# A change to a kernel

A Trainium2 kernel in Tile. Each change is traced through the code before it is run; then its result is given, and at the end why.

## The inputs

From the reference program:

~~~python
D_MODEL = 1024
BATCH = 1
SEQ = 256
DEPTH = 1
HEAD_DIM = 64
BLOCK = 128
DIL_PATTERNS = ((128, 1), (512, 4), (2048, 16))
N_DIL_GROUPS = 3
DIL_HEADS_PER_GROUP = 8
DIL_HEADS = N_DIL_GROUPS * DIL_HEADS_PER_GROUP
DIL_WIDTH = DIL_HEADS * HEAD_DIM
DIL_MERGED = DIL_HEADS_PER_GROUP * HEAD_DIM
SWA_WINDOW = 128
SWA_Q_HEADS = 16
SWA_KV_HEADS = 2
SWA_Q_WIDTH = SWA_Q_HEADS * HEAD_DIM
SWA_KV_WIDTH = SWA_KV_HEADS * HEAD_DIM
IN_WIDTHS = (DIL_WIDTH, DIL_WIDTH, DIL_WIDTH, SWA_Q_WIDTH, SWA_KV_WIDTH, SWA_KV_WIDTH, D_MODEL, D_MODEL)
IN_WIDTH = sum(IN_WIDTHS)
MOE_GROUPS = 4
EXPERTS_PER_GROUP = 8
N_EXPERTS = MOE_GROUPS * EXPERTS_PER_GROUP
TOP_K = 2
D_EXPERT = 512
RMS_EPS = 1e-6
kernel_name = 'hybrid_dilated_swa_sink_hiermoe_block'
_drawn_inputs = setup_inputs
def setup_inputs(seed: int = 0) -> dict:
    key = jax.random.key(seed)
    ks = jax.random.split(key, 20)
    f32 = jnp.float32
    def nrm(k, shape, fan_in):
        return jax.random.normal(k, shape, f32) * (fan_in ** -0.5)
    return {
        'x': jax.random.normal(ks[0], (BATCH, SEQ, D_MODEL), f32),
        'g_mix': 1.0 + 0.05 * jax.random.normal(ks[1], (DEPTH, D_MODEL), f32),
        'w_in': nrm(ks[2], (DEPTH, D_MODEL, IN_WIDTH), D_MODEL),
        'sinks': jax.random.normal(ks[3], (DEPTH, SWA_Q_HEADS), f32),
        'w_br_dil': nrm(ks[4], (DEPTH, DIL_MERGED, D_MODEL), DIL_MERGED),
        'w_br_swa': nrm(ks[5], (DEPTH, SWA_Q_WIDTH, D_MODEL), SWA_Q_WIDTH),
        'w_out': nrm(ks[6], (DEPTH, D_MODEL, D_MODEL), D_MODEL),
        'g_ffn': 1.0 + 0.05 * jax.random.normal(ks[7], (DEPTH, D_MODEL), f32),
        'w_group': nrm(ks[8], (DEPTH, D_MODEL, MOE_GROUPS), D_MODEL),
        'b_group': 0.01 * jax.random.normal(ks[9], (DEPTH, MOE_GROUPS), f32),
        'w_router': nrm(ks[10], (DEPTH, D_MODEL, N_EXPERTS), D_MODEL),
        'b_router': 0.01 * jax.random.normal(ks[11], (DEPTH, N_EXPERTS), f32),
        'w_e_gate': nrm(ks[12], (DEPTH, N_EXPERTS, D_MODEL, D_EXPERT), D_MODEL),
        'w_e_up': nrm(ks[13], (DEPTH, N_EXPERTS, D_MODEL, D_EXPERT), D_MODEL),
        'w_e_down': nrm(ks[14], (DEPTH, N_EXPERTS, D_EXPERT, D_MODEL), D_EXPERT),
        'g_final': 1.0 + 0.05 * jax.random.normal(ks[15], (D_MODEL,), f32),
    }
def setup_inputs(seed=0):
    import zlib
    import numpy as np
    out = dict(_drawn_inputs(seed))
    spreads = {}
    factors = {'b_group': 6.28, 'b_router': 3.94}
    for name, (base, spread) in spreads.items():
        noise = np.random.default_rng([zlib.crc32(name.encode()), seed]).standard_normal(out[name].shape)
        drawn = base * np.exp(spread * noise) if base else spread * noise
        out[name] = __import__('jax').numpy.asarray(drawn.astype(out[name].dtype))
    for name, factor in factors.items():
        out[name] = (out[name] * factor).astype(out[name].dtype)
    return out
~~~

## The kernel

This version passes the check below.

~~~python
from contextlib import ExitStack
import numpy as np
import concourse.bass as bass
import concourse.tile as tile
from concourse import mybir
from concourse._compat import with_exitstack
F32 = mybir.dt.float32
F32R = mybir.dt.float32r
I32 = mybir.dt.int32
U32 = mybir.dt.uint32
AF = mybir.ActivationFunctionType
ALU = mybir.AluOpType
AX = mybir.AxisListType
P = 128
T = 256
D = 1024
NT = T // P
NK = D // P
EPS = 1e-6
NE = 32
NG = 4
HID = 512
CAP = 32
REP = P // CAP
DIL_UNITS = (1, 4, 16)
DIL_BACK = (128, 128, 128)
O_QD, O_KD, O_VD, O_QS, O_KS, O_VS, O_GD, O_GS = 0, 1536, 3072, 4608, 5632, 5760, 5888, 6912
BIG = 1e30
NSLOT = 25
WARM = 6
RETIRE = ()
def _constants():
    p = np.arange(P)[:, None]
    c = np.arange(2 * P)[None, :]
    d0 = p - c[:, :P]
    d1 = p + P - c
    def dist(delta, unit, back, ratio):
        ok = (delta >= 0) & (delta % unit == 0) & (delta <= back * unit)
        return np.where(ok, delta * ratio, BIG)
    ratio = [2.0 ** (-8.0 * g / 3.0) for g in range(3)]
    cols = []
    for h in range(2):
        tok = 4 * (p % 64) + 2 * h + p // 64
        cols.append(dist(tok - (4 * (c % 64) + c // 64), DIL_UNITS[0], DIL_BACK[0], ratio[0]))
        for g in (1, 2):
            cols.append(dist(4 * (p % 64 - c[:, :64]), DIL_UNITS[g], DIL_BACK[g], ratio[g]))
    swa = [dist(d0, 1, 127, 1.0), dist(d1, 1, 127, 1.0)]
    big = np.concatenate(cols, axis=1)
    ident = np.eye(P)
    tri = (p < np.arange(P)[None, :]).astype(np.float64)
    ones = np.ones((P, P))
    count = np.tile(np.arange(1, CAP + 1)[None, :], (P, REP))
    eidx = np.tile(np.arange(NE)[None, :], (P, 1))
    gwt = np.tile(np.array([8.0, 4.0, 2.0, 1.0])[None, :], (P, 1))
    half = np.arange(P) // 64
    qd = np.stack([-0.125 / _sig_dil(2 * a + half) for a in range(4)], axis=1)
    qs = np.stack([-0.125 / _sig_swa(2 * a + half) for a in range(8)], axis=1)
    small = np.concatenate([ident, tri, ones, count, eidx, gwt, qd, qs] + swa, axis=1)
    return small.astype(np.float32), big.astype(np.float32)
def _sig_dil(i):
    return 2.0 ** (-(i + 1) / 3.0)
def _sig_swa(h):
    return 2.0 ** (-(h + 1) / 2.0)
C_ID, C_TRI, C_ONE, C_CNT, C_EIX, C_GWT, C_QD, C_QS, C_SWA = 0, 128, 256, 384, 512, 544, 548, 552, 560
C_SMALL = 944
C_BIG = 768
@with_exitstack
def tile_hybrid_block(
    ctx: ExitStack,
    tc: tile.TileContext,
    x, g_mix, w_in, sinks, w_br_dil, w_br_swa, w_out, g_ffn, w_group, b_group,
    w_router, b_router, w_e_gate, w_e_up, w_e_down, g_final, c_small, c_big, out,
):
    nc = tc.nc
    x, w_in, out = x[0], w_in[0], out[0]
    w_br_dil, w_br_swa, w_out = w_br_dil[0], w_br_swa[0], w_out[0]
    w_group, w_router = w_group[0], w_router[0]
    w_e_gate, w_e_up, w_e_down = w_e_gate[0], w_e_up[0], w_e_down[0]
    sb = ctx.enter_context(tc.tile_pool(name="sb", bufs=1))
    ps = ctx.enter_context(tc.tile_pool(name="ps", bufs=1, space=bass.MemoryType.PSUM))
    V, A, PE, SP = nc.vector, nc.scalar, nc.tensor, nc.sync
    def slot(i, shape, name, dt=F32):
        return sb.tile(shape, dt, tag=f"s{i}", name=name)
    quad = ps.tile([P, 4, 512], F32, tag="quad", name="quad")
    def bank(tag, shape, name):
        return ps.tile(shape, F32, tag=tag, name=name)
    def by_class(ap):
        return ap.rearrange("p (c j) -> p c j", c=4)
    def in_order(ap):
        return ap.rearrange("p (j c) -> p c j", c=4)
    x_rows = x.rearrange("(j c) d -> c j d", c=4)
    out_rows = out.rearrange("(j c) d -> c j d", c=4)
    def mm(o, lhsT, rhs, start, stop):
        return PE.matmul(o, lhsT, rhs, start=start, stop=stop, skip_group_check=True)
    xt = slot(0, [P, NT, D], "xt")
    cs = sb.tile([P, C_SMALL], F32, tag="cs", name="cs")
    ident = cs[:, C_ID:C_ID + P]
    grow = sb.tile([8, P], F32, tag="ct1", name="grow")
    frow = sb.tile([4, 2 * P], F32, tag="ct0", name="frow")
    SP.dma_start(xt[:, 0, :], x_rows[0:2])
    A.dma_start(ident, c_small[:, C_ID:C_ID + P])
    SP.dma_start(xt[:, 1, :], x_rows[2:4])
    A.dma_start(grow, g_mix[0].rearrange("(k p) -> k p", p=P))
    warm = sb.tile([P, 2], F32, tag="warm", name="warm")
    nc.gpsimd.memset(warm[:, 0:1], 1.0)
    nc.gpsimd.memset(warm[:, 1:2], EPS)
    eps = warm[:, 1:2]
    wout = sb.tile([P, 1], F32, tag="wout", name="wout")
    A.activation(wout, warm[:, 0:1], AF.Sqrt)
    spin = slot(24, [P, T], "spin")
    V.memset(spin[:, 0:T], 0.0)
    spun = bank("V", [P, 512], "spun")
    for _ in range(WARM):
        mm(spun[:, 0:T], spin[:, 0:P], spin[:, 0:T], True, True)
    class Stream:
        def __init__(self, items):
            self.items, self.tiles, self.n, self.free = items, {}, 0, [16, 17, 18, 19]
        def load(self):
            if self.n >= len(self.items):
                return
            src, k0, nk, c0, ncol = self.items[self.n]
            s = self.free.pop(0)
            t = slot(s, [P, 4, 512], f"w{self.n}")
            step = 2 if self.n == 0 else nk
            for j in range(0, nk, step):
                SP.dma_start(
                    t[:, j:j + step, :ncol],
                    src[(k0 + j) * P:(k0 + j + step) * P, c0:c0 + ncol].rearrange("(k p) c -> p k c", p=P),
                )
            self.tiles[self.n] = (t, s)
            self.n += 1
    units = []
    items = []
    def unit(src, nk, c0, ncol, kind, arg=None):
        first = len(items)
        for k0 in range(0, nk, 4):
            items.append((src, k0, min(4, nk - k0), c0, ncol))
        units.append(dict(first=first, nk=nk, ncol=ncol, kind=kind, arg=arg))
    for g in (1, 2, 0):
        unit(w_in, 8, O_QD + 512 * g, 512, "qd", g)
        unit(w_in, 8, O_KD + 512 * g, 512, "kd", g)
        unit(w_in, 8, O_VD + 512 * g, 512, "vd", g)
    unit(w_in, 8, O_KS, 256, "kvs")
    for j in range(2):
        unit(w_in, 8, O_QS + 512 * j, 512, "qs", j)
    for j in range(2):
        unit(w_in, 8, O_GD + 512 * j, 512, "gd", j)
    for j in range(2):
        unit(w_in, 8, O_GS + 512 * j, 512, "gs", j)
    for j in range(2):
        unit(w_br_dil, 4, 512 * j, 512, "brd", j)
    for j in range(2):
        unit(w_br_swa, 8, 512 * j, 512, "brs", j)
    for j in range(2):
        unit(w_out, 8, 512 * j, 512, "out", j)
    stream = Stream(items)
    for _ in range(4):
        stream.load()
    SP.dma_start(cs[:, P:], c_small[:, P:])
    SP.dma_start(frow, g_ffn[0].rearrange("(k c) -> k c", c=2 * P))
    cb = slot(9, [P, C_BIG], "cb")
    SP.dma_start(cb, c_big)
    sink = sb.tile([P, 16], F32, tag="sink", name="sink")
    SP.dma_start(sink, sinks[0:1, :].to_broadcast([P, 16]))
    wr = sb.tile([P, 4, 2, NG + NE], F32, tag="wr", name="wr")
    with nc.allow_non_contiguous_dma(reason="router weights: rows of 16 and 128 bytes, once"):
        for k2 in range(4):
            SP.dma_start(
                wr[:, k2, :, 0:NG], w_group[k2 * 256:(k2 + 1) * 256, :].rearrange("(p r) c -> p r c", r=2))
            SP.dma_start(
                wr[:, k2, :, NG:], w_router[k2 * 256:(k2 + 1) * 256, :].rearrange("(p r) c -> p r c", r=2))
    rb = sb.tile([P, NG + NE], F32, tag="rb", name="rb")
    SP.dma_start(rb[:, 0:NG], b_group[0:1, :].to_broadcast([P, NG]))
    SP.dma_start(rb[:, NG:], b_router[0:1, :].to_broadcast([P, NE]))
    conv_next = [0, 0]
    wtiles = {}
    wslot = {}
    def convert(order=lambda i: i):
        u, kp = conv_next
        if u >= len(units):
            return
        un = units[u]
        n, half = un["first"] + kp // 2, kp % 2
        while stream.n <= n:
            stream.load()
        raw, s = stream.tiles[n]
        nk = 2
        ncol = un["ncol"]
        w = slot(12 + convert.count % 4, [P, 2, 2, 512], f"wh{u}_{kp}", F32R)
        wslot[(u, kp)] = 12 + convert.count % 4
        convert.count += 1
        r = raw[:, 2 * half:2 * half + nk, :ncol]
        order(A.copy(w[:, 0, :, :ncol], r))
        order(V.tensor_tensor(
            out=w[:, 1, :, :ncol], in0=r, in1=w[:, 0, :, :ncol].bitcast(F32), op=ALU.subtract))
        wtiles[(u, kp)] = w
        last = kp == un["nk"] // 2 - 1
        if half == 1 or last:
            if stream.n < len(items) and n not in RETIRE:
                stream.free.append(s)
                stream.load()
            else:
                release(s)
        conv_next[:] = [u + 1, 0] if last else [u, kp + 1]
    convert.count = 0
    small = {}
    def sm(name, shape, dt=F32):
        return sb.tile(shape, dt, tag=name, name=name)
    def rstd_of(dst, ssq):
        A.activation(dst, ssq, AF.Sqrt, scale=1.0 / D, bias=eps)
        V.reciprocal(dst, dst)
    ht = slot(1, [P, NT, D], "ht")
    ssq = sm("ssq", [P, 2, 2])
    rs0 = sm("rs0", [P, 2])
    diag = sb.tile([P, 1024], F32, tag="PT", name="diag")
    hT_hi = slot(2, [P, NK, T], "hT_hi", F32R)
    hT_lo = slot(3, [P, NK, T], "hT_lo", F32R)
    pin = tc.keep_in_program_order
    gcol = sm("gcol", [P, 8])
    fcol = sm("fcol", [P, 4, 2])
    for t in range(NT):
        pin(A.activation(ht[:, t, 0:512], xt[:, t, 0:512], AF.Square, accum_out=ssq[:, t, 0:1]))
        pin(V.tensor_tensor_reduce(out=ht[:, t, 512:D], in0=xt[:, t, 512:D], in1=xt[:, t, 512:D], scale=1.0,
                                   scalar=0.0, op0=ALU.mult, op1=ALU.add, accum_out=ssq[:, t, 1:2]))
        if t == 1:
            gps = bank("A1", [P, 512], "gps")
            PE.transpose(gps[:, 0:8], grow, ident[0:8, 0:8])
            pin(V.tensor_copy(gcol, gps[:, 0:8]))
        pin(V.tensor_tensor(out=ssq[:, t, 0:1], in0=ssq[:, t, 0:1], in1=ssq[:, t, 1:2], op=ALU.add))
        rstd_of(rs0[:, t:t + 1], ssq[:, t, 0:1])
        pin(V.tensor_scalar(diag[:, t * P:(t + 1) * P], ident, rs0[:, t:t + 1], None, op0=ALU.mult))
    hps = [bank(b, [P, 512], f"hps{b}")[:, 0:T] for b in ("T", "V", "A0")] + [quad[:, k, 0:T] for k in range(4)]
    def turn(k):
        for t in range(NT):
            mm(hps[k][:, t * P:(t + 1) * P], xt[:, t, k * P:(k + 1) * P], diag[:, t * P:(t + 1) * P], True, True)
    for k in range(7):
        turn(k)
    for kq in range(4):
        convert(pin)
        for k in (2 * kq, 2 * kq + 1):
            pin(A.activation(hT_hi[:, k, :], hps[k], AF.Copy, scale=gcol[:, k:k + 1]))
            pin(V.scalar_tensor_tensor(
                out=hT_lo[:, k, :], in0=hps[k], scalar=gcol[:, k:k + 1],
                in1=hT_hi[:, k, :].bitcast(F32), op0=ALU.mult, op1=ALU.subtract))
            if k == 0:
                hps.append(bank("T", [P, 512], "hps7")[:, 0:T])
                turn(7)
    fps = bank("T", [P, 512], "fps")
    for r in range(2):
        PE.transpose(fps[:, 4 * r:4 + 4 * r], frow[:, r::2], ident[0:4, 0:4])
    V.tensor_copy(fcol.rearrange("p k r -> p r k"), fps[:, 0:8].rearrange("p (r k) -> p r k", r=2))
    qa = slot(4, [P, 2, 4, T], "qa", F32R)
    ka = slot(22, [P, 2, 4, T], "ka", F32R)
    kal = slot(21, [P, 4, T], "kal", F32R)
    qk = [None] + [slot(4 + g, [P, 2, 4, T], f"qk{g}") for g in (1, 2)]
    vd = [slot(7 + t, [P, 3, 512], f"v{t}") for t in range(NT)]
    kx = sb.tile([P, 2, T], F32R, tag="yh", name="kx")
    kxl = sb.tile([P, 2, T], F32R, tag="kxl", name="kxl")
    vst = sb.tile([P, 2, P], F32, tag="yl", name="vs")
    vs = [vst[:, t, :] for t in range(NT)]
    qs = [slot((10, 1)[b], [P, 8, T], f"qs{b}", F32R) for b in range(2)]
    yd = slot(11, [P, 2, 4, T], "yd", F32R)
    late = {}
    bankn = [0]
    def acc():
        bankn[0] ^= 1
        return bank(f"A{bankn[0]}", [P, 512], f"acc{acc.n}")
    acc.n = 0
    def three(o, a_hi, a_lo, b_hi, b_lo, start, stop):
        mm(o, a_hi, b_hi, start, False)
        mm(o, a_lo, b_hi, False, False)
        mm(o, a_hi, b_lo, False, stop)
    freed = []
    flip = [0]
    def copy_any(dst, src):
        flip[0] ^= 1
        if flip[0]:
            V.tensor_copy(dst, src)
        else:
            A.copy(dst, src)
    def evac(un, half, o):
        kind, arg = un["kind"], un["arg"]
        ov = o.rearrange("p (c t) -> p c t", c=2)
        if kind in ("gd", "gs"):
            c = 4 * arg + 2 * half
            copy_any(late[kind][:, c:c + 2, :], ov)
        elif kind == "kvs":
            vT = sb.tile([P, T], F32, tag="ct0", name="vT")
            for j in range(2):
                own = slice(64 * j, 64 * j + 64)
                for b in (j, 1 - j):
                    r = slice(64 * b, 64 * b + 64)
                    A.copy(in_order(kx[r, j, :]), by_class(ov[own, 0, :]))
                for b in range(2):
                    r = slice(64 * b, 64 * b + 64)
                    V.tensor_tensor(out=in_order(kxl[r, j, :]), in0=by_class(ov[own, 0, :]),
                                    in1=in_order(kx[own, j, :].bitcast(F32)), op=ALU.subtract)
            V.tensor_copy(in_order(vT), by_class(ov[:, 1, :]))
            tp = bank("T", [P, 512], "vsT")
            for t in range(NT):
                PE.transpose(tp[:, t * P:(t + 1) * P], vT[:, t * P:(t + 1) * P], ident)
            for t in range(NT):
                V.tensor_copy(vs[t], tp[:, t * P:(t + 1) * P])
        elif kind in ("qs", "qd"):
            for cc in range(2):
                c = 2 * half + cc
                src = ov[:, cc, :]
                if kind == "qd" and arg:
                    V.tensor_scalar(qk[arg][:, 0, c, :], src, cs[:, C_QD + c:C_QD + c + 1], None, op0=ALU.mult)
                    continue
                for b in range(2):
                    own, other = slice(64 * b, 64 * b + 64), slice(64 - 64 * b, 128 - 64 * b)
                    if kind == "qs":
                        j = C_QS + 4 * arg + c
                        hi, lo = (in_order(qs[b][r, 4 * arg + c, :]) for r in (own, other))
                        sv = by_class(src[own])
                    else:
                        j = C_QD + c
                        hi, lo = (qa[r, b, c, :] for r in (own, other))
                        sv = src[own]
                    A.activation(hi, sv, AF.Copy, scale=cs[own, j:j + 1])
                    V.scalar_tensor_tensor(out=lo, in0=sv, scalar=cs[own, j:j + 1], in1=hi.bitcast(F32),
                                           op0=ALU.mult, op1=ALU.subtract)
        elif kind == "kd" and arg == 0:
            c = slice(2 * half, 2 * half + 2)
            for b in range(2):
                own = slice(64 * b, 64 * b + 64)
                for r in (own, slice(64 - 64 * b, 128 - 64 * b)):
                    A.copy(ka[r, b, c, :], ov[own])
                V.tensor_tensor(out=kal[own, c, :], in0=ov[own], in1=ka[own, b, c, :].bitcast(F32), op=ALU.subtract)
        elif kind == "kd":
            A.copy(qk[arg][:, 1, 2 * half:2 * half + 2, :], ov)
        elif kind == "vd" and arg == 0:
            A.copy(vd[half][:, 0, :], o)
        elif kind == "vd":
            rows = slice(64 * (arg - 1), 64 * arg)
            A.copy(vd[half][rows, 1, :], o[0:64, :])
            V.tensor_copy(vd[half][rows, 2, :], o[64:128, :])
        elif kind == "brd":
            c = 4 * arg + 2 * half
            g = late["gd"][:, c:c + 2, :]
            V.tensor_tensor(out=g, in0=g, in1=ov, op=ALU.mult)
        elif kind == "brs":
            c = 4 * arg + 2 * half
            g = late["gs"][:, c:c + 2, :]
            V.tensor_tensor(out=g, in0=g, in1=ov, op=ALU.mult)
            V.tensor_tensor(out=g, in0=g, in1=late["gd"][:, c:c + 2, :], op=ALU.add)
            m_hi, m_lo = late["m_hi"], late["m_lo"]
            A.copy(m_hi[:, c:c + 2, :], g)
            V.tensor_tensor(out=m_lo[:, c:c + 2, :], in0=g, in1=m_hi[:, c:c + 2, :].bitcast(F32), op=ALU.subtract)
        elif kind == "out":
            for k in range(2):
                part = late["x"][:, half, 512 * arg + 256 * k:512 * arg + 256 * k + 256]
                V.tensor_tensor(out=part, in0=part, in1=o[:, 256 * k:256 * k + 256], op=ALU.add)
    def unit_steps(u):
        un = units[u]
        nkp = un["nk"] // 2
        kind = un["kind"]
        npass = 1 if kind == "kvs" else 2
        for half in range(npass):
            acc.n += 1
            o = acc()
            for kp in range(nkp):
                while (u, kp) not in wtiles:
                    convert()
                w = wtiles[(u, kp)]
                if kind in ("vd", "out"):
                    if kind == "vd":
                        a_hi, a_lo = hT_hi, hT_lo
                    else:
                        a_hi, a_lo = late["m_hi"], late["m_lo"]
                    for kk in range(2):
                        k = 2 * kp + kk
                        tt = slice(half * P, half * P + P)
                        three(o, a_hi[:, k, tt], a_lo[:, k, tt], w[:, 0, kk, :], w[:, 1, kk, :],
                              k == 0, k == un["nk"] - 1)
                else:
                    if kind == "brs":
                        b_hi, b_lo = late["ys_hi"], late["ys_lo"]
                    elif kind == "brd":
                        b_hi, b_lo = yd[:, 0], yd[:, 1]
                    else:
                        b_hi, b_lo = hT_hi, hT_lo
                    for cc in range(2):
                        c = 2 * half + cc if npass == 2 else cc
                        for kk in range(2):
                            k = 2 * kp + kk
                            three(o[:, cc * T:(cc + 1) * T], w[:, 0, kk, c * P:(c + 1) * P],
                                  w[:, 1, kk, c * P:(c + 1) * P], b_hi[:, k, :], b_lo[:, k, :],
                                  k == 0 and cc == 0, k == un["nk"] - 1)
                if half == npass - 1:
                    del wtiles[(u, kp)]
                    if conv_next[0] < len(units):
                        convert()
                    else:
                        freed.append(wslot[(u, kp)])
                if kp == nkp - 1:
                    evac(un, half, o)
                yield
    def softmax(pt_, parts, sinkcols=None):
        n = len(parts)
        nm = sb.tile([P, 4], F32, tag=f"nm{softmax.n % 2}", name=f"nm{softmax.n}")
        den = sb.tile([P, 4], F32, tag=f"den{softmax.n % 2}", name=f"den{softmax.n}")
        softmax.n += 1
        views = []
        c0 = 0
        for i, (s, dist, scale, init) in enumerate(parts):
            w = s.shape[-1]
            v = pt_[:, c0:c0 + w]
            c0 += w
            V.tensor_tensor_reduce(out=v, in0=s, in1=dist, scale=float(scale), scalar=init,
                                   op0=ALU.add, op1=ALU.min, accum_out=nm[:, i:i + 1])
            A.activation(v, v, AF.Exp, bias=nm[:, i:i + 1], scale=-1.0, accum_out=den[:, i:i + 1])
            views.append(v)
        if sinkcols is not None:
            es = sb.tile([P, 4], F32, tag="es", name=f"es{softmax.n}")
            V.tensor_tensor(out=es.rearrange("p (h q) -> p h q", h=2),
                            in0=nm.rearrange("p (h q) -> p h q", h=2),
                            in1=sinkcols.unsqueeze(2).to_broadcast([P, 2, 2]), op=ALU.add)
            A.activation(es, es, AF.Exp)
            V.tensor_tensor(out=den, in0=den, in1=es, op=ALU.add)
        V.reciprocal(den[:, 0:n], den[:, 0:n])
        for i, v in enumerate(views):
            V.tensor_scalar(v, v, den[:, i:i + 1], None, op0=ALU.mult)
    softmax.n = 0
    pps = slot(24, [P, 2, 768], "pps")
    nsink = sm("nsink", [P, 16])
    V.tensor_scalar(nsink, sink, -1.0, None, op0=ALU.mult)
    def swa_pair(a):
        kv = a // 4
        sc = quad[:, 2 * (a % 2):2 * (a % 2) + 2, :]
        for b in range(2):
            r = slice(64 * b, 64 * b + 64)
            for t in range(NT):
                q, o = qs[b][:, a, t * P:(t + 1) * P], sc[:, b, T * t:T * t + T]
                mm(o, q, kx[:, kv, :], True, False)
                mm(o, q[r], kxl[r, kv, :], False, True)
        pp = pps[:, a % 2, :]
        parts = []
        for b in range(2):
            h = 2 * a + b
            parts.append((sc[:, b, 0:P], cs[:, C_SWA:C_SWA + P], _sig_swa(h), nsink[:, h:h + 1]))
            parts.append((sc[:, b, T:2 * T], cs[:, C_SWA + P:C_SWA + P + T], _sig_swa(h), nsink[:, h:h + 1]))
        softmax(pp, parts, sink[:, 2 * a:2 * a + 2])
        yield
        pT = sb.tile([P, 768], F32, tag=("PT", "s23")[a % 2], name=f"spT{a}")
        for b in range(2):
            tp = bank("T", [P, 512], f"stp{a}_{b}")
            for j in range(3):
                PE.transpose(tp[:, j * P:(j + 1) * P], pp[:, 384 * b + j * P:384 * b + (j + 1) * P], ident)
            copy_any(pT[:, 384 * b:384 * b + 384], tp[:, 0:384])
            yield
        o = bank("V", [P, 512], f"spv{a}")
        for b in range(2):
            r = slice(64 * b, 64 * b + 64)
            mm(o[r, 0:T], vs[0][:, 64 * kv:64 * kv + 64], pT[:, 384 * b:384 * b + T], True, False)
        for b in range(2):
            r = slice(64 * b, 64 * b + 64)
            mm(o[r, P:T], vs[1][:, 64 * kv:64 * kv + 64], pT[:, 384 * b + T:384 * b + 384], False, True)
        ys_hi, ys_lo = late["ys_hi"], late["ys_lo"]
        hi, lo, on = by_class(ys_hi[:, a, :]), by_class(ys_lo[:, a, :]), in_order(o[:, 0:T])
        A.copy(hi, on)
        V.tensor_tensor(out=lo, in0=on, in1=hi.bitcast(F32), op=ALU.subtract)
        yield
    def dil_slot(i):
        a, b = i // 2, i % 2
        r = slice(64 * b, 64 * b + 64)
        sc = quad[:, 2 * (i % 2):2 * (i % 2) + 2, :]
        for h in range(2):
            q = qa[:, b, a, h * P:(h + 1) * P]
            mm(sc[:, h, 0:T], q, ka[:, b, a, :], True, False)
            mm(sc[:, h, 0:T], q[r], kal[r, a, :], False, True)
            for g in (1, 2):
                for cc in range(2):
                    cl = slice(P * h + 64 * cc, P * h + 64 * cc + 64)
                    mm(sc[64 * cc:64 * cc + 64, h, 192 + 64 * g:256 + 64 * g], qk[g][r, 0, a, cl], qk[g][r, 1, a, cl],
                       True, True)
        pp = pps[:, i % 2, :]
        softmax(pp, [(sc[:, h, 0:384], cb[:, 384 * h:384 * h + 384], _sig_dil(i), BIG) for h in range(2)])
        yield
        pT = sb.tile([P, 768], F32, tag=("PT", "s23")[i % 2], name=f"dpT{i}")
        for j in range(3):
            tp = bank("T", [P, 512], f"dtp{i}_{j}")
            for h in range(2):
                PE.transpose(tp[:, h * P:(h + 1) * P], pp[:, 384 * h + j * P:384 * h + (j + 1) * P], ident)
            copy_any(pT[:, T * j:T * j + T], tp[:, 0:T])
            yield
        if b == 0:
            late["dpv"] = bank("V", [P, 512], f"dpv{a}")
        o = late["dpv"]
        hc = slice(64 * i, 64 * i + 64)
        for t in range(NT):
            mm(o[r, 0:T], vd[t][:, 0, hc], pT[:, T * t:T * t + T], t == 0, False)
        for c in range(4):
            mm(o[r, 64 * c:64 * c + 64], vd[c // 2][:, 1 + c % 2, hc], pT[:, 2 * T + 64 * c:2 * T + 64 * c + 64],
               False, c == 3)
        if b == 1:
            A.copy(yd[:, 0, a, :], o[:, 0:T])
            V.tensor_tensor(out=yd[:, 1, a, :], in0=o[:, 0:T], in1=yd[:, 0, a, :].bitcast(F32), op=ALU.subtract)
        yield
    def pipelined(gens, parts):
        gens = list(gens)
        n = len(gens)
        for i in range(n + 2):
            if i < n:
                next(gens[i])
                yield
            mid = gens[i - 1] if 0 < i <= n else None
            if mid:
                next(mid)
                yield
            if i >= 2:
                for _ in gens[i - 2]:
                    yield
            if mid:
                for _ in range(parts - 1):
                    next(mid)
                    yield
    def interleave(main, side, ratio):
        credit = 0.0
        live = True
        for _ in main:
            credit += ratio
            while live and credit >= 1.0:
                credit -= 1.0
                live = next(side, "end") != "end"
        while live:
            live = next(side, "end") != "end"
    def steps_of(kinds):
        for u, un in enumerate(units):
            if un["kind"] in kinds:
                yield from unit_steps(u)
    chunk_items = []
    for e in range(NE):
        for k2 in range(4):
            chunk_items.append((e, 0, k2))
        for h in range(2):
            chunk_items.append((e, 1, h))
    ring = [20]
    chunks = {}
    nchunk = [0]
    def fill(t, e, what, i):
        if what == 0:
            for j, src in enumerate((w_e_gate, w_e_up)):
                SP.dma_start(
                    t[:, j * 1024:(j + 1) * 1024],
                    src[e, 256 * i:256 * (i + 1), :].rearrange("(p r) c -> p (r c)", r=2))
        else:
            parts = 2 if (e, i) == (NE - 1, 1) else 1
            rows = 256 // parts
            for j in range(parts):
                SP.dma_start(
                    t[:, 2048 // parts * j:2048 // parts * (j + 1)].rearrange("p (c o) -> p c o", o=D),
                    w_e_down[e, 256 * i + rows * j:256 * i + rows * (j + 1), :].rearrange("(c p) o -> p c o", p=P))
    def next_slot(name):
        nchunk[0] += 1
        return slot(ring[(nchunk[0] - 1) % len(ring)], [P, 2048], name)
    def release(*slots):
        for s in slots:
            ring.append(s)
            prefetch(1)
    def prefetch(n):
        for _ in range(n):
            m = nchunk[0]
            if m >= len(chunk_items):
                return
            e, what, i = chunk_items[m]
            t = next_slot(f"ew{m}")
            fill(t, e, what, i)
            chunks[(e, what, i)] = t
    rs2 = sm("rs2", [P, 2])
    ss2 = sm("ss2", [P, 2, 4])
    gate = sm("gate", [P, NT, NE])
    asg = sm("asg", [P, NT, NE])
    pos = sm("pos", [P, NT, NE])
    rt = {}
    def route_half(t, hh):
        x2 = late["x2"]
        if hh == 0 and t == 0:
            x2T = slot(6, [P, NT, D], "x2T")
            for i in range(NT):
                rt["x2T", i] = x2T[:, i, :]
        if hh == 0:
            rt["junk", t] = sb.tile([P, T], F32, tag=("yl", "kxl")[t], name=f"junk{t}")
        x2T, junk = rt["x2T", t], rt["junk", t]
        for k in range(2):
            tp = bank(("T", "V")[k], [P, 512], f"xtp{t}_{hh}_{k}")
            A.activation(junk[:, 0:256], late["x"][:, t, 512 * hh + 256 * k:512 * hh + 256 * k + 256], AF.Square,
                         accum_out=ss2[:, t, 2 * hh + k:2 * hh + k + 1])
            for r in range(2):
                PE.transpose(tp[:, r * P:(r + 1) * P], x2[:, t, 2 * hh + k, r, :], ident)
            V.tensor_copy(x2T[:, hh * 512 + 256 * k:hh * 512 + 256 * k + 256], tp[:, 0:256])
    def route_rstd(t):
        V.tensor_reduce(ss2[:, t, 0:1], ss2[:, t, :], axis=AX.X, op=ALU.add)
        rstd_of(rs2[:, t:t + 1], ss2[:, t, 0:1])
    def route_logits(t, hh):
        if hh == 0:
            rt["lp", t] = quad[:, t, :]
        lp, x2T = rt["lp", t], rt["x2T", t]
        for kr in range(4 * hh, 4 * hh + 4):
            rt["last"] = mm(lp[:, 0:NG + NE], x2T[:, kr * P:(kr + 1) * P], wr[:, kr // 2, kr % 2, :], kr == 0, kr == 7)
    def route_pick(t):
        lg = sm(f"lg{t}", [P, NG + NE])
        V.scalar_tensor_tensor(out=lg, in0=rt["lp", t][:, 0:NG + NE], scalar=rs2[:, t:t + 1], in1=rb,
                               op0=ALU.mult, op1=ALU.add)
        gm = sm(f"gm{t}", [P, 8])
        oh = sm(f"oh{t}", [P, 8])
        V.tensor_reduce(gm[:, 0:1], lg[:, 0:NG], axis=AX.X, op=ALU.max)
        V.scalar_tensor_tensor(out=oh[:, 0:4], in0=lg[:, 0:NG], scalar=gm[:, 0:1], in1=cs[:, C_GWT:C_GWT + 4],
                               op0=ALU.is_ge, op1=ALU.mult)
        V.tensor_reduce(gm[:, 1:2], oh[:, 0:4], axis=AX.X, op=ALU.max)
        V.tensor_scalar(oh[:, 4:8], oh[:, 0:4], gm[:, 1:2], -BIG, op0=ALU.not_equal, op1=ALU.mult)
        me = sm(f"me{t}", [P, NE])
        V.tensor_tensor(out=me.rearrange("p (g e) -> p g e", g=NG),
                        in0=lg[:, NG:].rearrange("p (g e) -> p g e", g=NG),
                        in1=oh[:, 4:8].unsqueeze(2).to_broadcast([P, NG, 8]), op=ALU.add)
        t8 = sm(f"t8{t}", [P, 8])
        i8 = sm(f"i8{t}", [P, 8], U32)
        f8 = sm(f"f8{t}", [P, 2])
        V.max(t8, me)
        V.max_index(i8, t8, me)
        V.tensor_copy(f8, i8[:, 0:2])
        a1 = sm(f"a1{t}", [P, NE])
        eix = cs[:, C_EIX:C_EIX + NE]
        V.tensor_scalar(a1, eix, f8[:, 0:1], None, op0=ALU.is_equal)
        V.scalar_tensor_tensor(out=asg[:, t, :], in0=eix, scalar=f8[:, 1:2], in1=a1, op0=ALU.is_equal, op1=ALU.add)
        rt["pick", t] = (lg, gm, oh, t8, a1)
    def route_place(t):
        pp_ = bank(f"A{t}", [P, 512], f"pos{t}")
        if t == 0:
            mm(pp_[:, 0:NE], cs[:, C_TRI:C_TRI + P], asg[:, 0, :], True, True)
        else:
            mm(pp_[:, 0:NE], cs[:, C_ONE:C_ONE + P], asg[:, 0, :], True, False)
            mm(pp_[:, 0:NE], cs[:, C_TRI:C_TRI + P], asg[:, 1, :], False, True)
        V.scalar_tensor_tensor(out=pos[:, t, :], in0=pp_[:, 0:NE], scalar=1.0, in1=asg[:, t, :], op0=ALU.add, op1=ALU.mult)
    def route_gates(t):
        lg, gm, oh, t8, a1 = rt["pick", t]
        wv = sm(f"wv{t}", [P, 8])
        V.tensor_scalar(gm[:, 2:3], gm[:, 0:1], -1.0, None, op0=ALU.mult)
        tc.keep_in_program_order(
            A.activation(oh[:, 0:4], lg[:, 0:NG], AF.Exp, bias=gm[:, 2:3], accum_out=wv[:, 0:1]))
        V.tensor_tensor(out=wv[:, 1:2], in0=t8[:, 1:2], in1=t8[:, 0:1], op=ALU.subtract)
        tc.keep_in_program_order(A.activation(wv[:, 2:3], wv[:, 1:2], AF.Exp))
        V.scalar_tensor_tensor(out=wv[:, 3:4], in0=wv[:, 2:3], scalar=1.0, in1=wv[:, 0:1], op0=ALU.add, op1=ALU.mult)
        V.reciprocal(wv[:, 4:5], wv[:, 3:4])
        V.tensor_tensor(out=wv[:, 5:6], in0=wv[:, 4:5], in1=wv[:, 2:3], op=ALU.mult)
        a2 = sm(f"a2{t}", [P, NE])
        V.tensor_tensor(out=a2, in0=asg[:, t, :], in1=a1, op=ALU.subtract)
        V.tensor_scalar(a1, a1, wv[:, 4:5], None, op0=ALU.mult)
        V.scalar_tensor_tensor(out=gate[:, t, :], in0=a2, scalar=wv[:, 5:6], in1=a1, op0=ALU.mult, op1=ALU.add)
    for i, _ in enumerate(steps_of(("qd", "kd", "vd"))):
        if i % 12 == 11 and i > 20 and nchunk[0] < len(ring):
            prefetch(1)
    late["gd"] = slot(0, [P, 8, T], "gd")
    interleave(steps_of(("kvs", "qs", "gd")), pipelined((dil_slot(i) for i in range(8)), 3), 40.0 / 34.0)
    release(7, 8, 9, 21, 22)
    A.activation(late["gd"], late["gd"], AF.Sigmoid)
    late["ys_hi"] = slot(4, [P, 8, T], "ys_hi", F32R)
    late["ys_lo"] = slot(5, [P, 8, T], "ys_lo", F32R)
    late["gs"] = slot(6, [P, 8, T], "gs")
    V.tensor_tensor(out=wr, in0=wr, in1=fcol.unsqueeze(3).to_broadcast([P, 4, 2, NG + NE]), op=ALU.mult)
    interleave(steps_of(("gs", "brd")), pipelined((swa_pair(a) for a in range(8)), 2), 32.0 / 23.0)
    release(2, 3, 10, 1, 24, 11)
    A.activation(late["gs"], late["gs"], AF.Sigmoid)
    A.activation(wout, warm[:, 0:1], AF.Sqrt)
    late["m_hi"] = sb.tile([P, 8, T], F32R, tag="PT", name="m_hi")
    late["m_lo"] = slot(23, [P, 8, T], "m_lo", F32R)
    for _ in steps_of(("brs",)):
        pass
    late["x"] = slot(4, [P, NT, D], "x_again")
    for t in range(NT):
        SP.dma_start(late["x"][:, t, :], x_rows[2 * t:2 * t + 2])
    release(0)
    late["x2"] = x2 = late["x"].rearrange("p t (k c r) -> p t k r c", k=4, r=2)
    outs = steps_of(("out",))
    for i, _ in enumerate(outs):
        release(*freed)
        freed.clear()
        if i == 9:
            route_half(0, 0)
        elif i == 10:
            route_half(1, 0)
        elif i == 12:
            route_half(0, 1)
            route_logits(0, 0)
        elif i == 13:
            route_rstd(0)
            route_logits(0, 1)
        elif i == 14:
            route_pick(0)
    release(*freed, 23)
    route_place(0)
    route_logits(1, 0)
    route_half(1, 1)
    route_rstd(1)
    route_logits(1, 1)
    release(6)
    route_pick(1)
    route_place(1)
    overi = sm("overi", [1, 1], I32)
    gov = sm("gov", [P, NT, NE])
    def count():
        cp = bank("V", [P, 512], "cnt")
        for t in range(NT):
            mm(cp[:, 0:NE], cs[:, C_ONE:C_ONE + P], asg[:, t, :], t == 0, t == NT - 1)
        cmax = sm("cmax", [P, 1])
        over = sm("over", [P, 1])
        V.tensor_reduce(cmax, cp[:, 0:NE], axis=AX.X, op=ALU.max)
        V.tensor_scalar(over, cmax, float(CAP), None, op0=ALU.is_gt)
        V.tensor_copy(overi, over[0:1, :])
        V.scalar_tensor_tensor(out=gov, in0=pos, scalar=float(CAP), in1=gate, op0=ALU.is_gt, op1=ALU.mult)
    wss = slot(5, [P, 2, 768], "wss")
    ws = [wss[:, i, :] for i in range(2)]
    xes = sb.tile([P, 2, D], F32, tag="PT", name="xes")
    yacc = quad.rearrange("p g (t c) -> p g t c", t=NT)
    xeT = {}
    started = [False]
    def gather(e0):
        q = e0 // REP % 2
        dp = ws[q][:, 0:256].rearrange("p (t s) -> p t s", t=NT)
        xe = xes[:, q, :]
        for t in range(NT):
            if e0 == 0 and t == 0:
                for j in range(REP):
                    nc.gpsimd.tensor_scalar(
                        dp[:, t, CAP * j:CAP * j + CAP], cs[:, C_CNT:C_CNT + CAP], pos[:, t, j:j + 1],
                        rs2[:, t:t + 1], op0=ALU.is_equal, op1=ALU.mult)
                continue
            eq = V.tensor_tensor(
                out=dp[:, t, :].rearrange("p (e s) -> p e s", e=REP),
                in0=cs[:, C_CNT:C_CNT + P].rearrange("p (e s) -> p e s", e=REP),
                in1=pos[:, t, e0:e0 + REP].unsqueeze(2).to_broadcast([P, REP, CAP]), op=ALU.is_equal)
            if e0 <= 2 * REP:
                tc.keep_in_program_order(eq)
            V.tensor_scalar(dp[:, t, :], dp[:, t, :], rs2[:, t:t + 1], None, op0=ALU.mult)
        xeT[e0 // REP] = xe
        for hh in range(2):
            g = bank("TV"[hh] if e0 == 0 else "T", [P, 512], f"ga{e0}_{hh}")
            for t in range(NT):
                for j in range(4):
                    kr = 4 * hh + j
                    mm(g[:, j * P:(j + 1) * P], x2[:, t, kr // 2, kr % 2, :], dp[:, t, :],
                       t == 0 and j == 0, t == NT - 1)
            for j in range(4):
                col = fcol[:, 2 * hh + j // 2, j % 2:j % 2 + 1]
                dst, src = xe[:, hh * 512 + j * P:hh * 512 + (j + 1) * P], g[:, j * P:(j + 1) * P]
                if j % 2:
                    A.activation(dst, src, AF.Copy, scale=col)
                else:
                    V.tensor_scalar(dst, src, col, None, op0=ALU.mult)
            yield
    def scatter_matrix(e):
        dd = ws[e % 2][:, 256:512].rearrange("p (t s) -> p t s", t=NT)
        for t in range(NT):
            eq = V.tensor_scalar(dd[:, t, :], cs[:, C_CNT:C_CNT + P], pos[:, t, e:e + 1], None, op0=ALU.is_equal)
            if e < 2:
                tc.keep_in_program_order(eq)
        cp_ = bank("T", [P, 512], f"ct{e}")
        for t in range(NT):
            PE.transpose(cp_[:, t * P:(t + 1) * P], dd[:, t, :], ident)
        for t in range(NT):
            mm(cp_[:, T:T + 1], dd[:, t, :], gate[:, t, e:e + 1], t == 0, t == NT - 1)
        ct = sb.tile([P, T], F32R, tag=f"ct{e % 2}", name=f"cts{e}")
        gsl = sb.tile([P, 1], F32, tag=f"gsl{e % 2}", name=f"gsl{e}")
        V.tensor_copy(ct, cp_[:, 0:T])
        V.tensor_copy(gsl, cp_[:, T:T + 1])
        return ct, gsl
    def gateup(e):
        gu = bank(f"A{e % 2}", [P, 512], f"gu{e}")
        xe = xeT[e // REP]
        s0 = (e % REP) * CAP
        for k2 in range(4):
            w = chunks[(e, 0, k2)].rearrange("p (u r c) -> p u r c", u=2, r=2)
            for r in range(2):
                kr = 2 * k2 + r
                for j in range(REP):
                    mm(gu[CAP * j:CAP * j + CAP, 0:256], xe[:, kr * P + s0:kr * P + s0 + CAP],
                       w[:, :, r, P * j:P * j + P], kr == 0, kr == 7)
            if k2 == 3:
                ac = ws[e % 2][:, 512:640]
                A.activation(ac, gu[:, 0:P], AF.Silu)
                if e == NE - 1:
                    tc.keep_in_program_order(A.activation(wout, warm[:, 0:1], AF.Sqrt))
                V.tensor_tensor(out=ac, in0=ac, in1=gu[:, P:2 * P], op=ALU.mult)
                acts[e] = ac
            yield
    acts = {}
    def finish(e):
        ac = acts.pop(e)
        tp = bank("T", [P, 512], f"atp{e}")
        PE.transpose(tp[:, 0:P], ac, ident)
        aT = ws[e % 2][:, 640:768]
        V.tensor_copy(aT, tp[:, 0:P])
        yield
        dn = bank("V", [P, 512], f"dn{e}")
        for c in range(4):
            w = chunks[(e, 1, c // 2)].rearrange("p (c o) -> p c o", c=2)
            for g in range(REP):
                mm(dn[CAP * g:CAP * g + CAP, 0:256], aT[:, CAP * c:CAP * c + CAP],
                   w[:, c % 2, 256 * g:256 * g + 256], c == 0, c == 3)
        ct, gsl = cts.pop(e)
        y_hi = sb.tile([P, 256], F32R, tag="yh", name=f"y_hi{e}")
        y_lo = sb.tile([P, 256], F32R, tag="yl", name=f"y_lo{e}")
        A.activation(y_hi, dn[:, 0:256], AF.Copy, scale=gsl)
        V.scalar_tensor_tensor(out=y_lo, in0=dn[:, 0:256], scalar=gsl, in1=y_hi.bitcast(F32),
                               op0=ALU.mult, op1=ALU.subtract)
        yield
        for t in range(NT):
            for i, yy in enumerate((y_hi, y_lo)):
                for g in range(REP):
                    r = slice(CAP * g, CAP * g + CAP)
                    mm(yacc[:, g, t, :], ct[r, t * P:(t + 1) * P], yy[r, :],
                       False, e == NE - 1 and i == 1)
        yield
    cts = {}
    def general():
        rv = nc.values_load(overi[0:1, 0:1], min_val=0, max_val=1)
        tl = [chunks[k] for k in sorted(chunks) if k[0] == NE - 1]
        with tc.If(rv > 0):
            h2T, wg, wd0, wd1, misc = tl[0], tl[1], tl[2], tl[3], tl[4]
            dg = misc[:, 0:256]
            aT = misc[:, 256:1280].rearrange("p (j t) -> p j t", j=4)
            ysc = misc[:, 1280:1792]
            gc = misc[:, 1792:1794]
            sgl = misc[:, 1794:2048]
            for t in range(NT):
                V.tensor_scalar(dg[:, t * P:(t + 1) * P], ident, rs2[:, t:t + 1], None, op0=ALU.mult)
            for kr in range(8):
                o = bank("T", [P, 512], f"ov{kr}")
                for t in range(NT):
                    mm(o[:, t * P:(t + 1) * P], x2[:, t, kr // 2, kr % 2, :], dg[:, t * P:(t + 1) * P], True, True)
                V.tensor_scalar(h2T[:, kr * T:(kr + 1) * T], o[:, 0:T], fcol[:, kr // 2, kr % 2:kr % 2 + 1], None,
                                op0=ALU.mult)
            wgv = wg.rearrange("p (u k r c) -> p u k r c", u=2, k=4, r=2)
            with tc.For_i(0, NE, 1) as e:
                for t in range(NT):
                    V.tensor_copy(gc[:, t:t + 1], gov[:, t, bass.ds(e, 1)])
                for i, wd in enumerate((wd0, wd1)):
                    SP.dma_start(
                        wd.rearrange("p (c o) -> p c o", c=2),
                        w_e_down[bass.ds(e, 1), 256 * i:256 * (i + 1), :].rearrange("a (c p) o -> p (a c) o", p=P))
                for j in range(4):
                    for u, src in enumerate((w_e_gate, w_e_up)):
                        for k2 in range(4):
                            SP.dma_start(
                                wgv[:, u, k2],
                                src[bass.ds(e, 1), 256 * k2:256 * (k2 + 1), j * P:(j + 1) * P].rearrange(
                                    "a (p r) c -> p (a r) c", r=2))
                    o = bank("T", [P, 512], f"og{j}")
                    for u in range(2):
                        for kr in range(8):
                            mm(o[:, u * T:(u + 1) * T], wgv[:, u, kr // 2, kr % 2, :], h2T[:, kr * T:(kr + 1) * T],
                               kr == 0, kr == 7)
                    A.activation(aT[:, j, :], o[:, 0:T], AF.Silu)
                    V.tensor_tensor(out=aT[:, j, :], in0=aT[:, j, :], in1=o[:, T:2 * T], op=ALU.mult)
                for t in range(NT):
                    for g in range(2):
                        o = bank("V", [P, 512], f"od{t}{g}")
                        for c in range(4):
                            wd = (wd0, wd1)[c // 2].rearrange("p (c o) -> p c o", c=2)
                            mm(o, aT[:, c, t * P:(t + 1) * P], wd[:, c % 2, 512 * g:512 * g + 512], c == 0, c == 3)
                        V.tensor_scalar(ysc, o, gc[:, t:t + 1], None, op0=ALU.mult)
                        for q in range(2):
                            mm(yacc[:, 2 * g + q, t, :], ident, ysc[:, 256 * q:256 * q + 256], False, False)
            A.activation(wout, gc[:, 0:1], AF.Sqrt)
    def run(g, n=1):
        for _ in range(n):
            next(g, None)
    with tc.issue_after(rt["last"].ins):
        for _ in gather(0):
            pass
    for t in range(NT):
        route_gates(t)
    count()
    fin = gat = iter(())
    for e in range(NE):
        if e % REP == 0 and e + REP < NE:
            gat = gather(e + REP)
        gu = gateup(e)
        run(gu)
        run(fin)
        if e == 0:
            for t in range(NT):
                for g in range(REP):
                    mm(yacc[:, g, t, :], ident, late["x"][:, t, 256 * g:256 * g + 256], t == 0, False)
        run(gu, 3)
        prefetch(4)
        fin = finish(e)
        cts[e] = scatter_matrix(e)
        run(fin)
        run(gat)
        run(fin)
        prefetch(2)
        if e == NE - 2:
            gf = next_slot("gf")
            SP.dma_start(gf[:, 0:D], g_final.rearrange("(a d) -> a d", a=1).to_broadcast([P, D]))
    run(fin)
    general()
    zq = next_slot("zq")
    zo = next_slot("zo")
    fs = sm("fs", [P, 2])
    fr = sm("fr", [P, 2])
    for t in range(NT):
        A.activation(zq[:, t * D:(t + 1) * D].rearrange("p (g c) -> p g c", g=4), yacc[:, :, t, :], AF.Square,
                     accum_out=fs[:, t:t + 1])
        rstd_of(fr[:, t:t + 1], fs[:, t:t + 1])
    for t in range(NT):
        for g in range(2):
            c = slice(t * D + g * 512, t * D + g * 512 + 512)
            V.scalar_tensor_tensor(
                out=zo[:, c].rearrange("p (g c) -> p g c", g=2), in0=yacc[:, 2 * g:2 * g + 2, t, :],
                scalar=fr[:, t:t + 1], in1=gf[:, g * 512:g * 512 + 512].rearrange("p (g c) -> p g c", g=2),
                op0=ALU.mult, op1=ALU.mult)
            SP.dma_start(out_rows[2 * t:2 * t + 2, :, g * 512:(g + 1) * 512], zo[:, c])
_INS = ["x", "g_mix", "w_in", "sinks", "w_br_dil", "w_br_swa", "w_out", "g_ffn", "w_group", "b_group",
        "w_router", "b_router", "w_e_gate", "w_e_up", "w_e_down", "g_final"]
def kernel(**inputs):
    import concourse.bacc as bacc
    from concourse.bass_utils import run_bass_kernel_spmd
    nc = bacc.Bacc("TRN2", target_bir_lowering=False, num_devices=1, dynamic_dma_scratch_size=512)
    arrays, args = {}, []
    def given(name, a):
        a = np.ascontiguousarray(a)
        arrays[name] = a
        args.append(nc.dram_tensor(name, a.shape, mybir.dt.from_np(a.dtype), kind="ExternalInput").ap())
    for name in _INS:
        given(f"in_{name}_dram", inputs[name])
    small, big = _constants()
    given("c_small_dram", small)
    given("c_big_dram", big)
    args.append(nc.dram_tensor("out_0_dram", inputs["x"].shape, F32, kind="ExternalOutput").ap())
    with tile.TileContext(nc) as tc:
        tile_hybrid_block(tc, *args)
    r = run_bass_kernel_spmd(nc, [arrays], core_ids=[0])
    return r.results[0]["out_0_dram"]
~~~

## The check

Each version is built for the chip and then run in the instruction-level simulator with its race detector on. The run must end, and the outputs must be finite and agree with the reference within bounds. A version can fail by a data race, a semaphore race, a deadlock, NaN or inf, wrong values, a read of memory that it has not written, or a refusal by the build. The simulator fills memory that was never written with NaN and refuses most reads of bytes that still belong to an earlier tile. Tile gives a tile its slot at its first write; tiles of one tag take their slots in the order in which the code first writes them, while other ready work may be reordered; a deadlock over slots is found when the kernel is built.

## Change 1, to the kernel above

~~~diff
--- before.py
+++ after.py
@@ -28,7 +28,6 @@
 BIG = 1e30
 NSLOT = 25
 WARM = 6
-RETIRE = ()
 def _constants():
     p = np.arange(P)[:, None]
     c = np.arange(2 * P)[None, :]
@@ -196,7 +195,7 @@
         wtiles[(u, kp)] = w
         last = kp == un["nk"] // 2 - 1
         if half == 1 or last:
-            if stream.n < len(items) and n not in RETIRE:
+            if stream.n < len(items):
                 stream.free.append(s)
                 stream.load()
             else:
@@ -712,7 +711,7 @@
     wss = slot(5, [P, 2, 768], "wss")
     ws = [wss[:, i, :] for i in range(2)]
     xes = sb.tile([P, 2, D], F32, tag="PT", name="xes")
-    yacc = quad.rearrange("p g (t c) -> p g t c", t=NT)
+    yacc = quad.rearrange("p b c -> p (b c)").rearrange("p (t g c) -> p g t c", t=NT, g=REP)
     xeT = {}
     started = [False]
     def gather(e0):
@@ -882,7 +881,7 @@
         if e == 0:
             for t in range(NT):
                 for g in range(REP):
-                    mm(yacc[:, g, t, :], ident, late["x"][:, t, 256 * g:256 * g + 256], t == 0, False)
+                    mm(yacc[:, g, t, :], ident, late["x"][:, t, 256 * g:256 * g + 256], g % 2 == 0, False)
         run(gu, 3)
         prefetch(4)
         fin = finish(e)
@@ -898,20 +897,24 @@
     general()
     zq = next_slot("zq")
     zo = next_slot("zo")
-    fs = sm("fs", [P, 2])
-    fr = sm("fr", [P, 2])
+    fs = sm("fs", [P, 2 * NT])
+    fr = sm("fr", [P, 2 * NT])
+    for b in range(2 * NT):
+        t, c = b // 2, slice(512 * b, 512 * b + 512)
+        A.activation(zq[:, c], quad[:, b, :], AF.Square, accum_out=fs[:, b:b + 1])
+        V.tensor_tensor(out=zo[:, c], in0=quad[:, b, :], in1=gf[:, 512 * (b % 2):512 * (b % 2) + 512], op=ALU.mult)
+        if b % 2 == 0:
+            A.activation(fr[:, b:b + 1], fs[:, b:b + 1], AF.Identity, scale=1.0 / D, bias=eps)
+        else:
+            A.activation(fs[:, b:b + 1], fs[:, b:b + 1], AF.Sqrt, scale=1.0 / D, bias=fr[:, b - 1:b])
+            V.reciprocal(fr[:, b:b + 1], fs[:, b:b + 1])
     for t in range(NT):
-        A.activation(zq[:, t * D:(t + 1) * D].rearrange("p (g c) -> p g c", g=4), yacc[:, :, t, :], AF.Square,
-                     accum_out=fs[:, t:t + 1])
-        rstd_of(fr[:, t:t + 1], fs[:, t:t + 1])
-    for t in range(NT):
-        for g in range(2):
-            c = slice(t * D + g * 512, t * D + g * 512 + 512)
-            V.scalar_tensor_tensor(
-                out=zo[:, c].rearrange("p (g c) -> p g c", g=2), in0=yacc[:, 2 * g:2 * g + 2, t, :],
-                scalar=fr[:, t:t + 1], in1=gf[:, g * 512:g * 512 + 512].rearrange("p (g c) -> p g c", g=2),
-                op0=ALU.mult, op1=ALU.mult)
-            SP.dma_start(out_rows[2 * t:2 * t + 2, :, g * 512:(g + 1) * 512], zo[:, c])
+        c = slice(t * D, t * D + D)
+        if t == 0:
+            A.activation(zo[:, c], zo[:, c], AF.Copy, scale=fr[:, 1:2])
+        else:
+            V.tensor_scalar(zo[:, c], zo[:, c], fr[:, 3:4], None, op0=ALU.mult)
+        SP.dma_start(out_rows[2 * t:2 * t + 2], zo[:, c])
 _INS = ["x", "g_mix", "w_in", "sinks", "w_br_dil", "w_br_swa", "w_out", "g_ffn", "w_group", "b_group",
         "w_router", "b_router", "w_e_gate", "w_e_up", "w_e_down", "g_final"]
 def kernel(**inputs):
~~~

### Trace

1. The hunks, in order.
- Hunk 1 removes `RETIRE = ()`.
- Hunk 2 drops `n not in RETIRE` from the test in `convert`, which touches stream slots 16 to 19.
- Hunk 3 changes the view `yacc` of PSUM tile `quad` [128, 4, 512] from bank g to the flat order (t g c).
- Hunk 4 changes the start flag of the residual seed from `t == 0` to `g % 2 == 0`.
- Hunk 5 widens `fs` and `fr` to [128, 4], reads `quad` bank by bank into `zq` and `zo`, adds Identity and Sqrt activations with bias, scales `zo` in place and issues two output DMAs instead of four.

2. Hunks 1 and 2. With an empty tuple, `n not in RETIRE` is true for every n, so the condition equals `stream.n < len(items)`. The name appears in no other line. The slot order is unchanged.

3. Hunk 3, the new map. The flat offset of `yacc[:, g, t, :]` is 1024t + 256g, with c = 2048 / (2·4) = 256. The bank is 2t + g // 2 and the column start is 256·(g % 2).
- (t0,g0) bank 0, columns 0:256; (t0,g1) bank 0, 256:512.
- (t0,g2) bank 1, 0:256; (t0,g3) bank 1, 256:512.
- (t1,g0) and (t1,g1) bank 2; (t1,g2) and (t1,g3) bank 3.

Each piece is 1 KiB, contiguous and inside one bank. Bank b thus holds token tile b // 2, model columns 512·(b % 2) to 512·(b % 2) + 512.

4. Hunk 4: does a start flag clear the bits of a piece already seeded? The Trainium skill (PSUM — Partial Sum Buffer) states that a first matmul clears the written-bits of the whole bank on the quadrants it writes, and that a later matmul without the flag overwrites where the bit is clear. The seed writes 128 partitions, in the order t outer, g inner.
- t0,g0: start, clears bank 0, writes 0:256.
- t0,g1: no start, bits clear at 256:512, overwrites the old score data and sets the bits.
- t0,g2: start, clears bank 1 only. t0,g3 overwrites 256:512.
- t1,g0 to g3 repeat this on banks 2 and 3.

Each bank gets one start, on its first write, so all eight pieces hold x with bits set. Every later write to `yacc`, in `finish` and in `general`, has start `False` and adds. The router logits in banks 0 and 1 (`quad[:, t, :]`) are read by `route_pick`, traced before the seed, and Tile orders that write after the read.

5. The scatter in `finish` under the new map. The lines are:
`for g in range(REP):`
`r = slice(CAP * g, CAP * g + CAP)`
`mm(yacc[:, g, t, :], ct[r, t * P:(t + 1) * P], yy[r, :], False, ...)`

Both operands start at partition 32g and span 32 partitions, so K = 32. The Trainium skill (TensorE: Matmul & The Clock Gate) states that operands sliced at partitions 32i land in distinct row groups and that such matmuls run concurrently, starting a few nanoseconds apart. So g = 0, 1, 2, 3 are row tiles (0,0), (32,0), (64,0), (96,0), each with 128 output partitions and 256 columns.

6. Which banks do those row tiles hit? Before the change g selected the bank: four row tiles, four banks, and each bank always written by the same row tile. After the change, for e = 0, t = 0, i = 0:
- g0, rows 0:32, bank 0, columns 0:256.
- g1, rows 32:64, bank 0, columns 256:512.
- g2, rows 64:96, bank 1, columns 0:256.
- g3, rows 96:128, bank 1, columns 256:512.

The trip i = 1 repeats banks 0, 0, 1, 1. For t = 1 the banks are 2, 2, 3, 3. The middle trip e = 16 and the last trip e = 31 have the same pattern, the last one with the stop flag at i = 1. The scatter of expert 0 is issued by `run(fin)` in trip e = 0 or e = 1: `finish` yields three times, two `run(fin)` follow its creation in trip 0, so the third segment runs at the first `run(fin)` of trip 1.

7. Does anything order g0 and g1? They are neighbours on TensorE, write all four quadrants of bank 0, and come from different row tiles. The PSUM page cited in step 4 states that different row tiles cannot access one bank at the same time, that software must synchronise them, and that such a pair on one bank and quadrant raised the collision error at four or more columns. Disjoint columns of the bank do not help. Tile gives two TensorE instructions queue order only, which does not suffice across row tiles; a safe form is a separate bank for each row tile. The two outputs do not overlap in bytes, and `mm` adds no wait. Matmuls start and end in program order, but that order allows them to overlap in time. The pair g0, g1 is an unordered same-bank write, and so is g2, g3.

8. `general`. Its write `yacc[:, 2 * g + q, t, :]` uses the full 128-row `ident`, one tile, with model columns 512g + 256q matching index 2g + q. The view carries the mapping, so the values land correctly if the branch runs.

9. Hunk 5, values. For b = 0, Square sums columns 0:512 of tile 0 into `fs[:, 0]`, and Identity gives `fr[:, 0]` = fs0/1024 + eps. For b = 1, Sqrt gives sqrt(fs1/1024 + fr0), the root of the mean square plus eps, and `fr[:, 1]` is its reciprocal. For b = 2 and 3 the same chain ends in `fr[:, 3]`. `zo[:, 512b:512b+512]` is the bank times `gf` columns 512·(b % 2), which agrees with step 3. Each column of `fs` and `fr` that is read has been written earlier in the loop.

10. Hunk 5, operands and order. ScalarE and VectorE both read `quad[:, b, :]`; Tile serialises two engines on one bank of a tensor. The `tensor_tensor` has one PSUM input. The bias `eps` is a [128, 1] SBUF pointer, and Copy takes a pointer scale without bias. The slots of `zq` and `zo` come from the same two `next_slot` calls, and all 2048 columns of `zo` are written before the scaling. Each DMA moves [128, 1024] to `out_rows[2t:2t+2]` of shape [2, 64, 1024], the mirror of the x load. The removed block held no manual waits.

11. Weighing. The seed flags, the tail arithmetic and the slots close. The one open fault is step 7: the new layout puts two row tiles into one bank, back to back, in every expert's scatter, on every schedule. It is first met at the scatter of expert 0, long before the tail. The printed lines do not show whether the builder itself checks this pair. The forecast is a PSUM bank conflict reported as a race.

Verdict before the run: it fails with a data race (chance of passing: 22 in 100).

### Result

The version failed with a data race.

~~~text
PsumBankConflict: PSUM bank conflict (core 0): PE WRITE(quad_61) and the earlier PE WRITE(quad_61) both use PSUM bank 0, partitions 0-31, and nothing orders them: the earlier instruction is PE instruction #2250 and engine PE is only synchronized with PE instructions through #2242. PSUM collision: two Tensor Engine matmuls from different row tiles (stationary operands at SBUF partitions 0 and 32, tiling mode 32x128) write the same PSUM bank quadrant (partitions 0-127 and 0-127) without ordering. The PE array runs different row tiles of one tiling mode concurrently; on trn2 this is NRT error 1004 (PSUM_COLLISION) at 4 or more fp32 columns per matmul and silently wrong sums at 1-2 columns.
Prior Instruction I-3493 :  PE Matmult wait:S[Activation_49]>=264 out=[dt.float32@quad_61_set:[[2048, 128], [1, 256]]] in=[dt.float32r@y_hi0_3475_set:[[256, 32], [1, 256]], dt.float32r@cts0_3434_set:[[256, 32], [1, 128]]] start_tensor_calc=False stop_tensor_calc=False tile_size=(32, 128) tile_position=(0, 0) 
Current Instruction I-3494 :  PE Matmult out=[dt.float32@quad_61_set+256:[[2048, 128], [1, 256]]] in=[dt.float32r@y_hi0_3475_set+8192:[[256, 32], [1, 256]], dt.float32r@cts0_3434_set+8192:[[256, 32], [1, 128]]] start_tensor_calc=False stop_tensor_calc=False tile_size=(32, 128) tile_position=(32, 0) 
~~~

## Trying a fix

Step 7 found it: I-3493 and I-3494 are its g0, g1 pair, reading `y_hi0` through `cts0` at tile positions (0, 0) and (32, 0), both writing `quad_61` bank 0, unordered (#2250; synchronized through #2242). The repair tried here gives each bank one row tile in the scatter, keeping the new layout.

~~~diff
--- before.py
+++ after.py
@@ -795,19 +795,20 @@
         for c in range(4):
             w = chunks[(e, 1, c // 2)].rearrange("p (c o) -> p c o", c=2)
-            for g in range(REP):
-                mm(dn[CAP * g:CAP * g + CAP, 0:256], aT[:, CAP * c:CAP * c + CAP],
-                   w[:, c % 2, 256 * g:256 * g + 256], c == 0, c == 3)
+            for g in range(2):
+                mm(dn[CAP * g:CAP * g + CAP, :], aT[:, CAP * c:CAP * c + CAP],
+                   w[:, c % 2, 512 * g:512 * g + 512], c == 0, c == 3)
         ct, gsl = cts.pop(e)
-        y_hi = sb.tile([P, 256], F32R, tag="yh", name=f"y_hi{e}")
-        y_lo = sb.tile([P, 256], F32R, tag="yl", name=f"y_lo{e}")
-        A.activation(y_hi, dn[:, 0:256], AF.Copy, scale=gsl)
-        V.scalar_tensor_tensor(out=y_lo, in0=dn[:, 0:256], scalar=gsl, in1=y_hi.bitcast(F32),
+        y_hi = sb.tile([P, 512], F32R, tag="yh", name=f"y_hi{e}")
+        y_lo = sb.tile([P, 512], F32R, tag="kxl", name=f"y_lo{e}")
+        h = slice(0, 2 * CAP)
+        A.activation(y_hi[h, :], dn[h, :], AF.Copy, scale=gsl[h, :])
+        V.scalar_tensor_tensor(out=y_lo[h, :], in0=dn[h, :], scalar=gsl[h, :], in1=y_hi[h, :].bitcast(F32),
                                op0=ALU.mult, op1=ALU.subtract)
         yield
         for t in range(NT):
             for i, yy in enumerate((y_hi, y_lo)):
-                for g in range(REP):
+                for g in range(2):
                     r = slice(CAP * g, CAP * g + CAP)
-                    mm(yacc[:, g, t, :], ct[r, t * P:(t + 1) * P], yy[r, :],
+                    mm(quad[:, 2 * t + g, :], ct[r, t * P:(t + 1) * P], yy[r, :],
                        False, e == NE - 1 and i == 1)
         yield
~~~

The down product now fills two 32-row groups of 512 columns, so row tile 0 writes only banks 0 and 2, row tile 32 only banks 1 and 3. Model columns match the seed and tail. `dn` fills one bank; `yh` and `kxl` already hold 512 words per partition, so SBUF does not grow, and rows 64 up are never read. The rewritten tail, not reached before, is the main remaining risk. Chance of passing: 88 in 100.

The patched version passed the check.

The pass confirms that the bank conflict is gone and that the outputs, rewritten tail included, agree with the reference; it was not run on a chip. It does not show whether the branch in `general` ran, and no hunk was tested alone. The patch cures the fault and keeps the change's layout. It gives up the four-way split: the down product uses two column tiles of 512 columns, the scatter two row tiles, not four. No other printed place needs mending.

## Why change 1 failed

The rule stands in the message and in the Trainium skill (PSUM — Partial Sum Buffer), which agree: different row tiles of one tiling mode must not write one bank quadrant unsynchronised, even at disjoint columns. At 256 columns a run on a chip would be expected to end with error 1004 (not run). Before the change, `quad.rearrange("p g (t c) -> p g t c", t=NT)` protected the same scatter, because g was the bank.

The trace in hindsight. Steps 6 and 7 hold. Step 11 left open whether the builder checks the pair; the build accepted it and the simulator reported it. The same conflict for g2 and g3, and in banks 2 and 3, follows from the map, but the message does not show it. The failing run showed nothing of the seed's values or of the tail. The patched version leaves those lines of steps 4, 9 and 10 as they were, and its outputs agree with the reference. The trace named no second fault, and none showed.

To carry over. When a change remaps a PSUM accumulator view, recompute the bank of every matmul that writes through it, including unchanged ones. Where operands are sliced at different 32-partition starts, check that no two such row tiles of one tiling mode write the same bank quadrant without a wait or an explicit drain, even at disjoint columns.
